# A change to a kernel

A Trainium2 kernel in raw Bass. Each change is traced through the code before it is run; then its result is given, and at the end why.

## The inputs

From the reference program:

~~~python
D_MODEL = 1024
BATCH = 1
SEQ = 256
DEPTH = 2
CHUNK = 64
N_MIXERS = 2
N_LAYERS_A = (DEPTH + N_MIXERS - 1) // N_MIXERS
N_LAYERS_B = DEPTH // N_MIXERS
CONV_A_WIDTH = 31
CONV_B_WIDTH = 3
N_GROUPS = 4
EXPERTS_PER_GROUP = 8
N_EXPERTS = N_GROUPS * EXPERTS_PER_GROUP
TOP_K = 2
D_EXPERT = D_MODEL // 2
ROUTE_BLOCK = 128
ALPHA = (2.0 * DEPTH) ** 0.25
BETA = (8.0 * DEPTH) ** -0.25
LN_EPS = 1e-5
HEAD_DIM = 64
ROPE_THETA = 10000.0
A_HEADS = 8
A_CONFIGS = ((128, 1), (512, 4), (2048, 16))
B_HEADS = 8
B_KV_HEADS = 2
B_WINDOW = 128
C_HEADS = 8
IDX_HEADS = 8
IDX_DIM = 64
TOPK_MAX = 256
QUERY_BLOCK = 128
BAND_BLOCK = 128
D_FF = 2816
DN_ALPHA = (2 * DEPTH) ** 0.25
DN_BETA = (8 * DEPTH) ** -0.25
A_W = A_HEADS * HEAD_DIM
B_QW = B_HEADS * HEAD_DIM
B_KW = B_KV_HEADS * HEAD_DIM
C_W = C_HEADS * HEAD_DIM
D_IN = sum(IN_SIZES)
_drawn_inputs = setup_inputs
def setup_inputs(seed=0):
    out = dict(first_inputs(seed))
    for name, value in second_inputs(seed + 1).items():
        if name != "x":
            out[name + "_2"] = value
    return out
def setup_inputs(seed=0):
    import zlib
    import numpy as np
    out = dict(_drawn_inputs(seed))
    spreads = {}
    factors = {'a_b_in': 6.142,
     'a_b_dw': 4.054,
     'a_ln_g': 15.743,
     'a_ln_b': 15.8,
     'a_b_out': 8.837,
     'r_b_group': 11.284,
     'r_b_expert': 7.376,
     'sink_b_2': 23.839,
     'mix_ln_b': 2.694,
     'ffn_ln_g': 2.783,
     'ffn_ln_b': 2.968}
    for name, (base, spread) in spreads.items():
        noise = np.random.default_rng([zlib.crc32(name.encode()), seed]).standard_normal(out[name].shape)
        drawn = base * np.exp(spread * noise) if base else spread * noise
        out[name] = __import__('jax').numpy.asarray(drawn.astype(out[name].dtype))
    for name, factor in factors.items():
        out[name] = (out[name] * factor).astype(out[name].dtype)
    return out
~~~

## The kernel

This version passes the check below. Parts that the changes do not touch are left out, as marked.

~~~python
from collections import namedtuple
from contextlib import ExitStack
import numpy as np
import concourse.bass as bass
from concourse import mybir
F32 = mybir.dt.float32
F32R = mybir.dt.float32r
U32 = mybir.dt.uint32
I32 = mybir.dt.int32
ALU = mybir.AluOpType
ACT = mybir.ActivationFunctionType
AX = mybir.AxisListType.X
P = 128
T = 256
D = 1024
KC = 8
# ... lines 17 to 20 left out
ALPHA = (2.0 * DEPTH) ** 0.25
# ... lines 22 to 25 left out
SLOT = 2048
NSLOT = 8
# ... lines 28 to 35 left out
SPAN = 256
# ... lines 37 to 42 stand in the diff
NVAL = 200
# ... lines 44 to 122 left out
    def mark(self, name, *label, by=1):
        if name not in self.sems:
            self.sems[name] = self.make(name)
        assert self.owner.setdefault(name, self.now) == self.now, (name, label)
        self.count[name] = self.count.get(name, 0) + by
        if self.blank:
            self.value[name, label] = self.count[name]
        assert self.value[name, label] >= self.count[name], (name, label)
        return self.sems[name], by
    def at(self, name, *label):
        if self.blank and (name, label) not in self.value:
            return None, 1
        assert self.value[name, label] > 0
        return self.sems[name], self.value[name, label]
# ... lines 137 to 149 left out
def hybrid_steps():
    out, ropes = [], []
    def raw():
        out.extend(("raw", name) for _, name in ropes if ("raw", name) not in out)
    def turn():
# ... lines 155 to 165 stand in the diff
    for f in range(2):
        proj("feat", ("k", f))
    first = [("feat", ("qi", f)) for f in range(4)] + [("vals",)] + [("feat", ("qc", f)) for f in range(4)]
    for n, step in enumerate(first):
# ... lines 170 to 183 left out
    def heads(br, fill):
# ... lines 185 to 189 left out
        def scores(j):
            turn()
            if j % 2 == 0:
                out.append(("scores", br, j // 2))
        if br == "c":
            scores(0)
# ... lines 196 to 207 stand in the diff
            if j < 3:
                scores(j + 1)
                if len(fill) > 1 and j < (1 if br == "a" else 2):
# ... lines 211 to 217 stand in the diff
                filler()
            if (br, j) == ("c", 3):
# ... lines 220 to 227 stand in the diff
                while fill:
# ... lines 229 to 241 left out
    for step in gates[7:] + branch("a"):
        proj(*step)
    return out
def program(nc, I, out):
    with ExitStack() as ctx:
        def sb(name, shape, dt=F32):
            return ctx.enter_context(nc.sbuf_tensor(name, shape, dt))
        sig = Signals(lambda name: ctx.enter_context(nc.semaphore(name)))
        mark, at = sig.mark, sig.at
        const = sb("const", [P, NCONST])
        ident = const[:, C_ID:C_ID + P]
        tri = const[:, C_TRI:C_TRI + P]
        i5 = const[:, C_I5:C_I5 + 512]
        ones = sb("ones", [P, P])
        ring = sb("ring", [P, NSLOT, SLOT])
        xa = sb("xa", [P, 2, D])
        vv = sb("vv", [P, 2, D])
# ... lines 259 to 277 left out
        small = sb("small", [P, 512])
# ... lines 279 to 289 left out
        YB = [ctx.enter_context(nc.psum_tensor(f"y{i}", [P, 512], F32)) for i in range(4)]
        WB = [ctx.enter_context(nc.psum_tensor(f"w{i}", [P, 512], F32)) for i in range(4)]
# ... lines 292 to 294 left out
        ca = small[:, 8:16]
# ... lines 296 to 321 left out
        cact = area(10496, KC, 32)
# ... lines 323 to 331 left out
        vh = zsp[:, :, :, :].rearrange("p a b t -> p (a b t)").rearrange("p (t d) -> p t d", t=2)
        vl = wsp[:, 0:2, 1, :]
# ... lines 334 to 338 left out
        oh_ = area(224, 2, 2, 32)
# ... lines 340 to 344 left out
        jk = area(504, 4, 32)
        oo = area(632, 2, 32)
        xg = area(768, 2, KC, SPAN)
        row_b = area(4864, D)
        Sg = wsp[:, 0:2, 0, 0:2 * SPAN].rearrange("p u (t n) -> p u t n", t=2)
# ... lines 350 to 371 left out
        va, vals = take(2, 512), take(2, NVAL)
# ... lines 373 to 375 left out
        raw, rot = take(2, T), take(2, T)
        gates = [take(KC, T), take(KC, T)]
        sm = take(4, 384)
        isc = take(384)
# ... lines 380 to 385 stand in the diff
        def col(name, i):
# ... lines 387 to 394 left out
        pieces, units, first = [], [], {}
# ... lines 396 to 411 left out
        def want_ada(l, cb, kc):
            wanted.append(("ada", l, cb, kc))
# ... lines 414 to 465 left out
        for kc in range(KC):
# ... lines 467 to 473 left out
        for kc in range(KC):
# ... lines 475 to 478 left out
        for kc in range(KC):
# ... lines 480 to 482 left out
        for f in range(KC):
            j, q = divmod(f, 2)
# ... lines 485 to 493 stand in the diff
        want_experts(1)
# ... lines 495 to 498 left out
        piece_of, unit_list = {}, [w for w in wanted if w[0] == "unit"]
# ... lines 500 to 515 left out
        for w in wanted:
# ... lines 517 to 521 left out
            elif w[0] == "ada":
# ... lines 523 to 529 stand in the diff
                src = I[("e_w_gate", "e_w_up")[u]][l, e_, 512 * g:512 * g + 512, :]
                piece_of[w] = len(pieces)
                assert len(pieces) % 2 == u
                pieces.append({"parts": [(lambda r: r, src.rearrange("(p k) n -> p (k n)", p=P))], "units": [],
# ... lines 534 to 581 left out
        later = ["ffn0"] + norms[norms.index("ffn1"):]
        h_bias = {"ffn0": ab_b[:, 1, :], "ffn1": colr("ffn_ln_b", 8, 8)}
        for l in range(DEPTH):
# ... lines 585 to 593 stand in the diff
# ... lines 594 to 635 left out
        def down_read(l, e_):
            return at("ring_read", "once", l, e_) if e_ in ONCE else at("ring_read", piece_of["down", l, e_, 1])
        def up_read(l, e_):
            return at("ring_read", piece_of["up", l, e_, 3])
# ... lines 640 to 645 stand in the diff
            return a.rearrange("p (g k q) -> p g k q", g=2, k=4)
        def by_two(a):
            return a.rearrange("p (q c) -> p q c", c=2)
        def sync_engine(sp):
# ... lines 650 to 696 left out
            for n, piece in enumerate(pieces):
# ... lines 698 to 714 left out
                if n == FIRST_ADA:
                    sp.dma_start(xa[:, :, :], I["x"][0].rearrange("(t p) d -> p t d", p=P)).then_inc(*mark("in_x", 0, by=16))
                if n >= NSLOT:
# ... lines 718 to 723 stand in the diff
                    sp.dma_start(view(ring[:, n % NSLOT, :]), src).then_inc(*mark(f"ring{n % NSLOT}", n, by=16))
                for l in range(DEPTH):
                    if n == piece_of["down", l, E - 1, 1] and not sig.blank:
# ... lines 727 to 733 left out
        def tensor_engine(pe):
            def ada(l, cb, kc):
                n = piece_of["ada", l, cb, kc]
                if kc == 0:
                    if (l, cb) == (0, 0):
# ... lines 739 to 747 stand in the diff
                for g in range(4):
# ... lines 749 to 754 stand in the diff
                    pe.wait_ge(*at("ada_col", 0, 0))
                elif (l, cb) == (1, 0):
                    pe.wait_ge(*at("a_u", KC - 1))
# ... lines 758 to 764 stand in the diff
            def spread(l, which, banks):
                pe.wait_ge(*at("ada_col", l, 1 + which))
# ... lines 767 to 800 left out
            def router(l, n):
# ... lines 802 to 813 left out
                for t in range(2):
                    o = YB[1 + t][:, 0:40]
                    for kc in range(KC):
                        if kc % 4 == 0:
# ... lines 818 to 823 stand in the diff
            def first_two_x(i):
                def product(u, w, h, start=False):
                    for kc in range(KC):
                        if u == 0 and w == 0 and kc % 2 == 0:
                            pe.wait_ge(*(hi_done if h is hh else lo_done)(kc // 2))
                        ins = pe.matmul(a_pair(0)[u], halves(i + u)[w][:, kc * P:(kc + 1) * P], h[:, kc, :], start=start and kc == 0,
                                        stop=h is hl and kc == KC - 1)
                    return ins
# ... lines 832 to 848 left out
            def keep_busy(bank, times):
                for _ in range(times):
                    pe.matmul(bank[:, 0:T], ident, vecs[:, 0:T], start=True, stop=True)
# ... lines 852 to 944 left out
            def out_rows(key, between=lambda k: None):
                i0 = first[key]
                kept = HELD if i0 + 3 in held else 0
                for k in range(KC - 3):
                    pe.wait_ge(*low_done(i0 + k))
                    pe.wait_ge(*at("z_hi", key, k))
                    pe.wait_ge(*at("z_lo", key, k))
                    (first_tokens if i0 + k in held else row)(k, KC, i0 + k, *z_tiles(key, k))
                    between(k)
                last_rows(key, KC, lambda k: i0 + k, lambda k: z_tiles(key, k), kept)
# ... lines 955 to 1022 left out
            def mixer_b():
                i0 = first["b"]
                for f in range(KC):
# ... lines 1026 to 1034 left out
                    b = WB[2 * f % 4 + 1]
# ... lines 1036 to 1073 stand in the diff
                    i = banks[0] % 4
                    banks[0] += 1
                    if i in freed:
                        pe.wait_ge(*at(*freed[i]))
                    freed[i] = (name, *label)
                    return WB[i]
                def gather(g, q):
# ... lines 1081 to 1098 stand in the diff
                    for h in range(2):
                        if e_ % GROUP == 0:
                            pe.wait_ge(*at("xg_s", l, g, 2 * h))
                            pe.wait_ge(*at("xg_v", l, g, 2 * h + 1))
# ... lines 1103 to 1133 left out
                def turn(e_):
                    i = e_ % 2
                    b = bank("he", l, e_)
                    pe.wait_ge(*at("hd", l, e_))
                    for c in range(2):
                        ins = pe.transpose(b[:, c * P:(c + 1) * P], hd[:, i, c * P:(c + 1) * P], ident)
                    ins.then_inc(*mark("hd_turned", l, e_))
                    if e_ % 2 == 0:
                        g, u, x0 = e_ // GROUP, (e_ // GROUP) % 2, CAP * (e_ % GROUP)
                        b = bank("ct", l, e_ // 2)
                        if e_ % GROUP == 0:
                            pe.wait_ge(*at("weighed", l, g, 1, 2))
                            pe.wait_ge(*at("same", 0))
                        for t in range(2):
                            pe.matmul(b[:, t * P:(t + 1) * P], Sg[:, u, t, x0:x0 + P], same[:, :], start=True, stop=True)
                        for t in range(2):
                            ins = pe.matmul(b[:, T:T + P], ones[:, :], Cg[:, u, t, x0:x0 + P], start=t == 0, stop=t == 1)
                        ins.then_inc(*mark("ct_turned", l, e_ // 2))
# ... lines 1152 to 1188 left out
                def spread_scale(h):
                    b = bank("row_made", h)
                    pe.wait_ge(*at("fold_b", 0))
                    for q in range(4):
# ... lines 1193 to 1203 stand in the diff
                    if l == 0 and e_ == 1:
                        ada_turn(1, 1)
# ... lines 1206 to 1481 left out
        def vector_engine(ve):
            def ada_col(l, cb):
                ve.wait_ge(*at("ada_turned", l, cb))
                src = ada_cols(l, cb)[:, :].rearrange("p (j g r) -> p j g r", j=4, g=4)[:, :, :, 0]
                dst = mcol[:, l, cb * 16:(cb + 1) * 16].rearrange("p (g j) -> p j g", g=4)
                ve.tensor_tensor(dst, src, colr("ada_b", 48 * l + 16 * cb, 16).rearrange("p (g j) -> p j g", g=4), ALU.add).then_inc(
                    *mark("ada_col", l, cb))
# ... lines 1489 to 1529 left out
                def low(u):
                    ve.wait_ge(*hi_done(u))
                    ve.tensor_tensor(hl[:, 2 * u:2 * u + 2, :], ht[:, u, :, :], hh[:, 2 * u:2 * u + 2, :].bitcast(F32),
                                     ALU.subtract).then_inc(*mark("h_lo_v", u))
# ... lines 1534 to 1542 left out
            def norm(n, gate):
# ... lines 1544 to 1546 left out
                def half(t, h):
# ... lines 1548 to 1550 left out
                    if (t, h) == (0, 0):
                        if nx >= 0:
                            ve.wait_ge(*x_done(norms[nx]))
                        else:
# ... lines 1555 to 1560 stand in the diff
                        ve.wait_ge(*at("w_used", last_unit(key)))
# ... lines 1562 to 1712 left out
            def rotary_tables():
# ... lines 1714 to 1732 left out
# ... lines 1733 to 1739 stand in the diff
                    ve.tensor_tensor(uB[:, f, 2:2 + T], WB[2 * f % 4][:, T:2 * T] if f else YB[1][:, 0:T], tmpB[:, f % 4, :],
                                     ALU.mult).then_inc(*mark("b_u", f))
                    if f in (1, 2):
                        for h in range(2):
# ... lines 1744 to 1751 stand in the diff
                    ve.tensor_scalar(zB[:, f, :], uB[:, f, 0:T], col("b_w_dw", f), None, ALU.mult).then_inc(*mark("b_conv", f, 0))
                    for i in (1, 2):
                        ve.wait_ge(*at("b_conv", f, i - 1))
# ... lines 1755 to 1766 stand in the diff
# ... lines 1767 to 1808 left out
                def both(t):
                    ve.wait_ge(*at("route_v", l, "oh0", t))
                    ve.wait_ge(*at("route_v", l, "oh1", t))
                    ve.scalar_tensor_tensor(oo[:, t, :], oh_[:, t, 0, :], 1.0, oh_[:, t, 1, :], ALU.mult, ALU.add).then_inc(
                        *mark("route_v", l, "oo", t))
                def negative(t, j):
                    ve.wait_ge(*at("route_v", l, ("gmax", "emax")[j], t))
# ... lines 1816 to 1823 stand in the diff
# ... lines 1824 to 1832 left out
                def choose(g, t):
                    u = g % 2
                    if g >= 2 and t == 0:
                        ve.wait_ge(*at("gathered", l, g - 2, 3))
                        ve.wait_ge(*at("ct_turned", l, 2 * (g - 2) + 1))
                    ve.wait_ge(*(at("route_v", l, "sg0", t) if g == 0 else at("route_v", l, f"sg{g}")))
                    ve.tensor_scalar(Sg[:, u, t, :], i5[:, 0:SPAN], sg[:, g, 2 * t:2 * t + 1], None, ALU.is_equal).then_inc(
# ... lines 1840 to 1846 stand in the diff
                    for name, after, make in (
                            ("w1", "e2", lambda t: ve.tensor_scalar(sc[:, t, 4:5], sc[:, t, 3:4], 1.0, None, ALU.add)),
# ... lines 1849 to 1894 left out
                choose(0, 0)
                for j in range(2):
# ... lines 1897 to 1907 stand in the diff
# ... lines 1908 to 1941 left out
                def gathered(g, q):
                    u = g % 2
                    ve.wait_ge(*at("gathered", l, g, q))
                    if g == 0:
                        ve.wait_ge(*at("route_s", "scale", l))
                    if g >= 2 and q == 1:
# ... lines 1948 to 1963 stand in the diff
                        i = e_ % 2
                        ve.wait_ge(*at("silu", l, e_))
                        b = bank_of(("up", e_))
# ... lines 1967 to 2102 left out
            def hybrid(key, l, n):
# ... lines 2104 to 2110 left out
                for s in steps:
# ... lines 2112 to 2185 left out
                    elif s[0] == "branch":
# ... lines 2187 to 2191 left out
                        for c in range(2):
# ... lines 2193 to 2200 left out
                            else:
# ... lines 2202 to 2209 stand in the diff
# ... lines 2210 to 2215 left out
                        ve.tensor_tensor(ol[:, j, :], bo[:, 0:256], oh[:, j, :].bitcast(F32), ALU.subtract).then_inc(
# ... lines 2217 to 2219 left out
# ... lines 2220 to 2226 stand in the diff
                    if c == 0:
# ... lines 2228 to 2237 left out
                if br == "b":
                    sk = sink[:, l, 2 * j:2 * j + 2, :].rearrange("p h t -> p (h t)")
                    ve.tensor_tensor(mx, mx, sk, ALU.max).then_inc(*mark("soft_v", key, br, j, "sink"))
                    ve.wait_ge(*at("soft_v", key, br, j, "sink"))
                ve.tensor_scalar(nmx, mx, -1.0, None, ALU.mult).then_inc(*mark("soft_v", key, br, j, "neg"))
                if br == "b":
# ... lines 2244 to 2249 stand in the diff
                    ve.wait_ge(*at("soft_v", key, br, j, "den"))
# ... lines 2251 to 2261 left out
            ve.tensor_copy(cact, ca.unsqueeze(2).to_broadcast([P, KC, 32])).then_inc(*mark("act_c", 0))
# ... lines 2263 to 2310 left out
        def scalar_engine(ac):
# ... lines 2312 to 2328 left out
            def to_feature_later(n):
                for t in range(2):
                    for f in range(KC):
                        ac.wait_ge(*at("n_turned", n, t, bank_end(n, t, f)))
                        ac.activation(hh[:, f, t * P:(t + 1) * P], turned_at(n, t, f), ACT.Identity, bias=h_bias[n][:, f:f + 1]).then_inc(
                            *mark("h_hi", n, t, f))
            def z_high(key, k, dst, src, *ready):
# ... lines 2336 to 2342 stand in the diff
            def mixer_a():
# ... lines 2344 to 2395 left out
                for f in range(KC):
# ... lines 2397 to 2400 left out
                    if f >= 2:
# ... lines 2402 to 2413 stand in the diff
                    ac.wait_ge(*at("w_used", i0 + 3 * f + 1))
                    ac.copy(tmpB[:, f % 4, :], (WB[2 * f % 4] if f else YB[0])[:, 0:T]).then_inc(*mark("b_raw", f))
# ... lines 2416 to 2419 left out
                        z_high("b_out", f - 1, z_tiles("b_out", f - 1)[0], zB[:, f - 1, :], "b_z", f - 1)
# ... lines 2421 to 2424 left out
            def moe(l, n):
                order = moe_banks(l)
                def bank_of(what):
                    return WB[order.index(what) % 4][:, :]
                def gathered(g, q):
                    u = g % 2
                    ac.wait_ge(*at("gathered", l, g, q))
                    if g == 0:
                        ac.wait_ge(*at("route_s", "scale", l))
                    if g >= 2 and q == 0:
# ... lines 2435 to 2441 stand in the diff
                        ac.wait_ge(*(down_read(l, 3) if name[0:3] == "mix" else x_done(f"mix{l}")))
                    ac.wait_ge(*at("scale_rows", name, v, h))
                    ac.activation(lnp[:, v, h * 512:(h + 1) * 512], bank_of((name, v, h)), ACT.Copy,
                                  scale=1.0 if name == "ffn1" else ALPHA).then_inc(*mark("ln_scaled", name, v, h))
# ... lines 2446 to 2543 left out
            def hybrid(key, l):
# ... lines 2545 to 2551 left out
                for s in steps:
# ... lines 2553 to 2592 left out
                    elif s[0] == "index":
                        ac.wait_ge(*at("idx_dots", key, s[1]))
                        for h in range(4 * s[1], 4 * s[1] + 4):
                            if h >= 2:
                                ac.wait_ge(*at("idx_sum", key, h - 2))
# ... lines 2598 to 2604 stand in the diff
                        ac.wait_ge(*at("soft_v", key, br, j, "neg"))
# ... lines 2606 to 2661 left out
        def pool_engine(po):
# ... lines 2663 to 2679 left out
            def mixer_a():
# ... lines 2681 to 2694 left out
# ... lines 2695 to 2714 stand in the diff
# ... lines 2715 to 2734 left out
            def hybrid(key, l):
# ... lines 2736 to 2738 left out
                for s in steps:
                    if s[0] == "raw":
# ... lines 2741 to 2744 left out
# ... lines 2745 to 2751 stand in the diff
# ... lines 2752 to 2781 left out
                hi, lo = z_tiles("b_out", f)
# ... lines 2783 to 2793 left out
        late_pe, late_ve, late_ac, late_dma, late_in, late_step = [
            ctx.enter_context(nc.semaphore("late_" + name)) for name in ("pe", "ve", "ac", "dma", "in", "step")]
# ... lines 2796 to 2799 left out
        for name, run in (("sp", sync_engine), ("pe", tensor_engine), ("ve", vector_engine), ("ac", scalar_engine), ("po", pool_engine)):
# ... lines 2801 to 2849 left out
~~~

## The check

Each version is built for the chip and then run in the instruction-level simulator with its race detector on. The run must end, and the outputs must be finite and agree with the reference within bounds. A version can fail by a data race, a semaphore race, a deadlock, NaN or inf, wrong values, a read of memory that it has not written, or a refusal by the build. The simulator fills memory that was never written with NaN and refuses most reads of bytes that still belong to an earlier tile.

## Change 1, to the kernel above

~~~diff
--- before.py
+++ after.py
@@ -37,6 +37,7 @@
 SEG = ((0, 128), (128, 384))
 ADA_ORDER = ((0, 1), (0, 2))
 ADA_AT = (0, 2, 4, 6, 8, 10, 12, 14, 16)
+ADA_V = (0, 0, 1, 2, 3, 5, 6, 7, 8)
 C_ID, C_INV, C_SAME, C_MA, C_MB, C_MC, C_IO, C_IG, C_TRI, C_I5 = 0, 128, 129, 161, 545, 929, 1313, 1345, 1377, 1505
 NFIRST = 161
 NCONST = 2017
@@ -155,11 +156,20 @@
         raw()
         out.extend(ropes)
         ropes.clear()
+    open_ = []
+    def divide():
+        out.extend(open_)
+        open_.clear()
+    def front(br, j):
+        out.append(("front", br, j))
+    def exps(br, j):
+        out.append(("exps", br, j))
+        open_.append(("divide", br, j))
     def proj(*step):
         out.append(step)
-        if step == ("va", 0):
-            raw()
-        else:
+        raw()
+        divide()
+        if step != ("va", 0):
             turn()
         if step[0] == "feat":
             ropes.append(("rope", step[1]))
@@ -196,12 +206,13 @@
         turn()
         proj(*fill.pop(0))
         raw()
-        out.append(("softmax", br, 0))
+        front(br, 0)
+        exps(br, 0)
         for j in range(4):
             if (br, j) == ("c", 0):
+                front(br, 1)
                 proj(*fill.pop(0))
-                raw()
-                out.append(("softmax", br, 1))
+                exps(br, 1)
                 points[0] -= 1
             elif (br, j) != ("a", 2):
                 filler()
@@ -211,7 +222,8 @@
                     proj(*fill.pop(0))
                     raw()
                 if (br, j) not in (("c", 0), ("b", 2)):
-                    out.append(("softmax", br, j + 1))
+                    front(br, j + 1)
+                    exps(br, j + 1)
             if (br, j) == ("a", 3):
                 proj("gate", 0, 6)
             else:
@@ -220,8 +232,11 @@
                 out.append(("scores", "b", 0, 0))
             out.append(("turned", br, j))
             if (br, j) == ("b", 2):
-                out.append(("softmax", br, 3))
-            turn()
+                front(br, 3)
+                exps(br, 3)
+                raw()
+            else:
+                turn()
             if br != "a" and j == 3:
                 out.append(("scores", "b", 0, 1) if br == "c" else ("scores", "a", 0))
             elif (br, j) == ("a", 2):
@@ -380,6 +395,7 @@
         pt = take(2, 384)
         maskc = take(384)
         stt = take(2, 2, 4)
+        ada_acc = vv[:, :, :].rearrange("p t d -> p (t d)")
         mT = vv[:, :, :].rearrange("p a (b t) -> p (a b) t", t=T)
         oh = zsp[:, :, 0, :]
         ol = zsp[:, :, 1, :]
@@ -485,9 +501,8 @@
             want_cols("b_in", I["b_w_in"][0], D + 256 * j, q)
             want_cols("b_in", I["b_w_in"][0], 2 * D + 256 * j, q)
             want_cols("b_in", I["b_w_in"][0], 256 * j, q)
-            if 1 <= f < 5:
-                for kc in range(2 * f - 2, 2 * f):
-                    want_ada(1, 2, kc)
+            for kc in range(ADA_V[f], ADA_V[f + 1]):
+                want_ada(1, 2, kc)
         want_stage("b_out")
         for k in range(KC):
             want_row("b_out", I["b_w_out"][0], k)
@@ -523,7 +538,7 @@
                 _, l, cb, kc = w
                 piece_of[w] = len(pieces)
                 pieces.append({"parts": [(lambda r: r, I["ada_w"][l, kc * P:(kc + 1) * P, cb * 2048:(cb + 1) * 2048])],
-                               "units": []})
+                               "units": [], "by_v": (l, cb) == (1, 2)})
             elif w[0] == "up":
                 _, l, e_, h = w
                 g, u = divmod(h, 2)
@@ -585,9 +600,9 @@
             for j in range(3):
                 h_bias[f"n{l}{j}"] = colr("ln_b_2", 8 * (3 * l + j), 8)
         def ada_sum(l, cb):
-            return YB[2] if (l, cb) == (0, 2) else YB[0]
+            return {(0, 2): YB[2], (1, 2): WB[1]}.get((l, cb), YB[0])
         def ada_cols(l, cb):
-            return {(0, 2): YB[3], (1, 0): WB[1]}.get((l, cb), YB[1])
+            return {(0, 2): YB[3], (1, 0): WB[1], (1, 2): WB[0]}.get((l, cb), YB[1])
         def shift_last(copy, r, g):
             f = KC - 1
             return copy(u4[32 * r:32 * r + 32, (f - CONV_V) % SHIFTED, g, :], uA[32 * g:32 * g + 32, f, r:r + UW])
@@ -640,6 +655,10 @@
         def gathers_at(e_):
             g = e_ // GROUP + 1
             return [(g, e_ % GROUP)] if g < E // GROUP else []
+        def first_rows(kc):
+            if kc in (1, 3):
+                return YB[1 + kc // 2][:, 0:SPAN]
+            return WB[kc // 2][:, SPAN * (kc % 2):SPAN * (kc % 2) + SPAN]
         def by_four(a):
             return a.rearrange("p (g q k) -> p g k q", g=2, k=4)
         def in_chunks(a):
@@ -718,6 +737,8 @@
                     if pieces[n - NSLOT]["units"]:
                         for i in pieces[n - NSLOT]["units"]:
                             sp.wait_ge(*low_done(i))
+                    elif pieces[n - NSLOT].get("by_v"):
+                        sp.wait_ge(*at("ada_added", n - NSLOT))
                     else:
                         sp.wait_ge(*at("ring_read", pieces[n - NSLOT].get("read", n - NSLOT)))
                 for view, src in piece["parts"]:
@@ -739,9 +760,6 @@
                         pe.wait_ge(*at("act_c", 0))
                     elif (l, cb) == (1, 1):
                         pe.wait_ge(*at("norm_v", "mix0", "gated", 0, 1))
-                    elif (l, cb) == (1, 2):
-                        pe.wait_ge(*at("act_c", 1))
-                        pe.wait_ge(*at("b_raw", 0))
                     elif (l, cb) != (0, 2):
                         pe.wait_ge(*at("ada_row", *{(0, 1): (0, 0), (1, 0): (0, 1)}[l, cb]))
                 pe.wait_ge(*at(f"ring{n % NSLOT}", n))
@@ -749,6 +767,12 @@
                     ins = pe.matmul(ada_sum(l, cb)[32 * g:32 * g + 32, :], cact[:, kc, :], ring[:, n % NSLOT, g * 512:(g + 1) * 512],
                                     start=kc == 0, stop=kc == KC - 1)
                 ins.then_inc(*mark("ring_read", n))
+            def ada_total():
+                pe.wait_ge(*at("ada_added", piece_of["ada", 1, 2, KC - 1]))
+                pe.wait_ge(*at("b_gate", 6))
+                for g in range(4):
+                    ins = pe.matmul(ada_sum(1, 2)[32 * g:32 * g + 32, :], ones[:, 0:32], ada_acc[:, g * 512:(g + 1) * 512], start=True, stop=True)
+                ins.then_inc(*mark("ring_read", "ada_v"))
             def ada_turn(l, cb):
                 pe.wait_ge(*at("ada_row", l, cb))
                 if (l, cb) == (0, 1):
@@ -758,7 +782,7 @@
                 elif (l, cb) == (1, 1):
                     pe.wait_ge(*at("route_v", 0, "fixed", 0))
                 elif (l, cb) == (1, 2):
-                    pe.wait_ge(*at("b_u", 0))
+                    pe.wait_ge(*at("b_u", 6))
                 for j in range(4):
                     ins = pe.transpose(ada_cols(l, cb)[:, j * P:(j + 1) * P], mrow[:, j * P:(j + 1) * P], ident)
                 ins.then_inc(*mark("ada_turned", l, cb))
@@ -818,6 +842,9 @@
                             pe.wait_ge(*at("route_s", "n_t", l, t, kc // 4))
                         ins = pe.matmul(o, n_t[:, t, kc, :], wr_n[:, kc, :], start=kc == 0, stop=kc == KC - 1)
                     ins.then_inc(*mark("route_pe", "logits", l, t))
+                if l == 0:
+                    for kc in range(2):
+                        ada(1, 1, kc)
                 pe.wait_ge(*at("route_v", l, "oo", 0))
                 pe.matmul(YB[3][:, 0:32], tri, oo[:, 0, :], start=True, stop=True).then_inc(*mark("route_pe", "ranks", l, 0))
                 router_scale(l)
@@ -1036,38 +1063,32 @@
                     if f >= 2:
                         pe.wait_ge(*at("b_gate", f - 2))
                     proj(b[:, 0:T], i0 + 3 * f + 2)
-                    if 1 <= f < 5:
-                        for kc in range(2 * f - 2, 2 * f):
-                            ada(1, 2, kc)
-                    if f == 6:
-                        ada_turn(1, 2)
                     if f == 3:
                         pe.wait_ge(*at("x_part", 1, 1))
                         spread(1, 0, YB[2:4])
                 pe.wait_ge(*at("gate_wide", 1, 0, 1))
-                pe.wait_ge(*at("ada_col", 1, 2))
-                out_rows("b_out")
+                def between(k):
+                    if k == 2:
+                        ada_total()
+                    elif k == 4:
+                        ada_turn(1, 2)
+                out_rows("b_out", between)
             def moe(l, n):
                 key = ("moe", l)
                 router(l, n)
                 b = YB[3]
                 if l == 0:
-                    for kc in range(2):
+                    for kc in range(2, 5):
                         ada(1, 1, kc)
                 else:
-                    keep_busy(WB[0], 3)
+                    keep_busy(WB[0], 1)
                 pe.wait_ge(*at("route_v", l, "oo", 1))
-                w = WB[1]
-                pe.matmul(w[:, 0:32], ones[:, :], oo[:, 0, :], start=True, stop=False)
-                pe.matmul(w[:, 0:32], tri, oo[:, 1, :], start=False, stop=True).then_inc(*mark("route_pe", "ranks", l, 1))
                 pe.wait_ge(*at("route_v", l, "rk1", 0))
-                pe.matmul(b[:, 64:96], ones[:, :], oo[:, 0, :], start=True, stop=False)
-                pe.matmul(b[:, 64:96], ones[:, :], oo[:, 1, :], start=False, stop=True).then_inc(*mark("route_pe", "counts", l))
+                pe.matmul(b[:, 32:64], ones[:, :], oo[:, 0, :], start=True, stop=False)
+                pe.matmul(b[:, 32:64], tri, oo[:, 1, :], start=False, stop=True).then_inc(*mark("route_pe", "ranks", l, 1))
                 if l == 0:
-                    for kc in range(2, 4):
+                    for kc in range(5, KC):
                         ada(1, 1, kc)
-                else:
-                    keep_busy(WB[0], 4)
                 banks = [0]
                 freed = {}
                 def bank(name, *label):
@@ -1081,18 +1102,43 @@
                     u = g % 2
                     b = bank("xg_v" if q % 2 else "xg_s", l, g, q)
                     if q == 0:
-                        pe.wait_ge(*at("chosen", l, g))
-                    if g == 0 and q == 3:
-                        pe.wait_ge(*at("route_s", "scale", l))
+                        pe.wait_ge(*at("chosen", l, g, "whole", 1))
                     for k in range(2):
                         kc = 2 * q + k
                         for t in range(2):
                             for j, a in enumerate((vh, vl)):
-                                if g == 0 and kc % 4 == 0:
-                                    pe.wait_ge(*(at("route_s", "v_hi", l, t, kc // 4) if j == 0 else at("v_lo", l, t, kc // 4)))
                                 ins = pe.matmul(b[:, SPAN * k:SPAN * k + SPAN], a[:, t, kc * P:(kc + 1) * P], Sg[:, u, t, :],
                                                 start=t == 0 and j == 0, stop=t == 1 and j == 1)
                     ins.then_inc(*mark("gathered", l, g, q))
+                def gather_first():
+                    for q in range(4):
+                        bank("xg_v" if q % 2 else "xg_s", l, 0, q)
+                    def product(kc, t, a, first=False, last=False):
+                        return pe.matmul(first_rows(kc), a[:, t, kc * P:(kc + 1) * P], Sg[:, 0, t, :], start=first, stop=last)
+                    def low(kc):
+                        for t in range(2):
+                            if kc % 4 == 0:
+                                pe.wait_ge(*at("v_lo", l, t, kc // 4))
+                            ins = product(kc, t, vl, last=t == 1)
+                        return ins
+                    for t in range(2):
+                        pe.wait_ge(*at("chosen", l, 0, "whole", t))
+                        for kc in (0, 1, 2, 3, 4, 6):
+                            if kc in (0, 4):
+                                pe.wait_ge(*at("route_s", "v_hi", l, t, kc // 4))
+                            if kc == 6:
+                                pe.wait_ge(*at("route_s", "scale", l))
+                            product(kc, t, vh, first=t == 0)
+                    for kc in (0, 1, 2, 3, 4, 6):
+                        ins = low(kc)
+                        if kc in (1, 3):
+                            ins.then_inc(*mark("gathered", l, 0, kc // 2))
+                    for kc in (5, 7):
+                        for t in range(2):
+                            product(kc, t, vh, first=t == 0)
+                        low(kc).then_inc(*mark("gathered", l, 0, kc // 2))
+                    pe.matmul(b[:, 64:96], ones[:, :], oo[:, 0, :], start=True, stop=False)
+                    pe.matmul(b[:, 64:96], ones[:, :], oo[:, 1, :], start=False, stop=True).then_inc(*mark("route_pe", "counts", l))
                 def up(e_):
                     g, u, x0 = e_ // GROUP, (e_ // GROUP) % 2, CAP * (e_ % GROUP)
                     b = bank("hd", l, e_)
@@ -1193,11 +1239,7 @@
                         c = 4 * h + q
                         ins = pe.matmul(b[:, q * P:(q + 1) * P], ab_b[:, 0, c:c + 1].to_broadcast([P, P]), ident, start=True, stop=True)
                     ins.then_inc(*mark("scale_rows", h))
-                for q in range(4):
-                    gather(0, q)
-                if l == 0:
-                    for kc in range(4, KC):
-                        ada(1, 1, kc)
+                gather_first()
                 for e_ in range(E + 3):
                     if e_ < E:
                         up(e_)
@@ -1555,6 +1597,8 @@
                             ve.wait_ge(*at("bias_v", 2))
                         if gate is None:
                             ve.wait_ge(*at("gate_wide", int(n[3]), 0, 1))
+                        if n == "mix1":
+                            ve.wait_ge(*at("ring_read", "ada_v"))
                     if (t, h) != (1, 1):
                         ve.wait_ge(*at("y_part", key, t, h))
                     else:
@@ -1733,7 +1777,16 @@
                 ve.tensor_scalar(cos[:, :], cos[:, :], -2.0, 1.0, ALU.mult, ALU.add).then_inc(*mark("angle", 10))
             def mixer_b():
                 i0 = first["b"]
-                ve.tensor_copy(cact, ca.unsqueeze(2).to_broadcast([P, KC, 32])).then_inc(*mark("act_c", 1))
+                def add_ada(kc):
+                    n = piece_of["ada", 1, 2, kc]
+                    ve.wait_ge(*at(f"ring{n % NSLOT}", n))
+                    if kc == 0:
+                        ve.wait_ge(*at("n_turned", "ffn0", 1, KC - 1))
+                        ve.tensor_scalar(ada_acc, ring[:, n % NSLOT, :], ca[:, 0:1], None, ALU.mult).then_inc(*mark("ada_added", n))
+                    else:
+                        ve.wait_ge(*at("ada_added", piece_of["ada", 1, 2, kc - 1]))
+                        ve.scalar_tensor_tensor(ada_acc, ring[:, n % NSLOT, :], ca[:, kc:kc + 1], ada_acc, ALU.mult, ALU.add).then_inc(
+                            *mark("ada_added", n))
                 for f in range(KC):
                     weight_lows(ve, i0 + 3 * f + 5)
                     ve.wait_ge(*at("b_raw", f))
@@ -1744,8 +1797,6 @@
                             new_x("ffn0", f - 1, h)
                     if f == 4:
                         spread(1, 0, None)
-                    if f == KC - 1:
-                        ada_col(1, 2)
                     ve.wait_ge(*at("b_u", f))
                     if f == 0:
                         ve.wait_ge(*at("b_pad", 0))
@@ -1755,12 +1806,15 @@
                         ve.scalar_tensor_tensor(zB[:, f, :], uB[:, f, i:i + T], col("b_w_dw", i * 8 + f), zB[:, f, :], ALU.mult,
                                                 ALU.add).then_inc(*mark("b_conv", f, i))
                     weight_lows(ve, i0 + min(3 * f + 6, 3 * KC + 2))
+                    for kc in range(ADA_V[f], ADA_V[f + 1]):
+                        add_ada(kc)
                     ve.wait_ge(*at("b_conv", f, 2))
                     ve.wait_ge(*at("b_gate", f))
                     ve.tensor_tensor(zB[:, f, :], zB[:, f, :], gbB[:, f, :], ALU.mult).then_inc(*mark("b_z", f))
                 for k in range(KC):
                     weight_lows(ve, first["b_out"] + min(k + AHEAD + 1, KC))
-                    if k == 3:
+                    if k == 6:
+                        ada_col(1, 2)
                         fold_mix(1)
             def moe(l, n):
                 def v(label, make):
@@ -1816,8 +1870,8 @@
                     ve.tensor_scalar(neg[:, t, j:j + 1], m8[:, t, j, 0:1], -1.0, None, ALU.mult).then_inc(*mark("route_v", l, f"neg{j}", t))
                 def rank(t, j):
                     ve.wait_ge(*at("route_pe", "ranks", l, t))
-                    b, i = (YB[3], WB[1])[t], 2 * t + j
-                    ve.tensor_tensor_reduce(jk[:, i, :], oh_[:, t, j, :], b[:, 0:32], 1.0, 0.0, ALU.mult, ALU.add,
+                    i = 2 * t + j
+                    ve.tensor_tensor_reduce(jk[:, i, :], oh_[:, t, j, :], YB[3][:, 32 * t:32 * t + 32], 1.0, 0.0, ALU.mult, ALU.add,
                                             rk[:, i:i + 1]).then_inc(*mark("route_v", l, f"rk{j}", t))
                 def slots(t):
                     two = slice(2 * t, 2 * t + 2)
@@ -1840,7 +1894,11 @@
                         *mark("chosen", l, g, t))
                     ve.wait_ge(*at("chosen", l, g, t))
                     ve.scalar_tensor_tensor(Sg[:, u, t, :], i5[:, 0:SPAN], sg[:, g, 2 * t + 1:2 * t + 2], Sg[:, u, t, :].bitcast(F32),
-                                            ALU.is_equal, ALU.add).then_inc(*mark("chosen", l, g))
+                                            ALU.is_equal, ALU.add).then_inc(*mark("chosen", l, g, "whole", t))
+                def row_low(t, h):
+                    ve.wait_ge(*at("route_s", "v_hi", l, t, h))
+                    ve.tensor_tensor(in_chunks(vl[:, t, :])[:, h, :, :], by_four(vv[:, t, :])[:, h, :, :],
+                                     in_chunks(vh[:, t, :].bitcast(F32))[:, h, :, :], ALU.subtract).then_inc(*mark("v_lo", l, t, h))
                 def slots_of(g):
                     v((f"sg{g}",), lambda: ve.tensor_scalar(sg[:, g, :], sg[:, 0, :], -float(SPAN) * g, None, ALU.add))
                 def token_weights():
@@ -1897,11 +1955,11 @@
                     rank(1, j)
                 slots(1)
                 choose(0, 1)
+                for h in range(2):
+                    for t in range(2):
+                        row_low(t, h)
                 done[0] = done[1] = "sg0"
                 prior[0] = ("sg0", 1)
-                slots_of(1)
-                for t in range(2):
-                    choose(1, t)
                 ve.wait_ge(*at("route_pe", "counts", l))
                 v(("cnt",), lambda: ve.tensor_copy(cnt[:, :], YB[3][:, 64:96]))
                 if l == 0:
@@ -1948,16 +2006,19 @@
                         ve.wait_ge(*at("ring_read", piece_of["up", l, GROUP * (g - 2) + GROUP - 1, 3]))
                     for k in range(2):
                         kc = 2 * q + k
-                        ve.tensor_scalar(xg[:, u, kc, :], bank_of(("gather", g, q))[:, SPAN * k:SPAN * k + SPAN],
+                        ve.tensor_scalar(xg[:, u, kc, :], first_rows(kc) if g == 0 else bank_of(("gather", g, q))[:, SPAN * k:SPAN * k + SPAN],
                                          ab[:, 2, kc:kc + 1], ab[:, 3, kc:kc + 1], ALU.mult, ALU.add).then_inc(*mark("xg_v", l, g, q))
                 order = moe_banks(l)
                 def bank_of(what):
                     return WB[order.index(what) % 4][:, :]
                 gathered(0, 1)
+                slots_of(1)
+                gathered(0, 3)
                 token_weights()
-                gathered(0, 3)
                 weigh(0, 0)
                 weigh(0, 1)
+                for t in range(2):
+                    choose(1, t)
                 other_slots()
                 for e_ in range(E + 3):
                     if e_ < E:
@@ -2202,8 +2263,10 @@
                                 ve.scalar_tensor_tensor(g, g, 1.0, bb, ALU.add, ALU.mult).then_inc(*mark("merged_v", key, br, f))
                     elif s[0] == "scores":
                         lows(3)
-                    elif s[0] == "softmax":
+                    elif s[0] == "front":
                         softmax(key, l, s[1], s[2])
+                    elif s[0] == "divide":
+                        softmax_end(key, s[1], s[2])
                     elif s[0] == "finish":
                         _, br, j = s
                         bo = WB[3]
@@ -2220,7 +2283,7 @@
             def softmax(key, l, br, j):
                 u = j % 2
                 mask = {"c": maskc, "b": const[:, C_MB:C_MB + 384], "a": const[:, C_MA:C_MA + 384]}[br]
-                mx, dn = stt[:, u, 0, :], stt[:, u, 1, :]
+                mx = stt[:, u, 0, :]
                 c = "cba".index(br) * 4 + j
                 for q in range(2):
                     ve.wait_ge(*at("scores", key, br, j // 2))
@@ -2244,6 +2307,11 @@
                     t4 = small[:, 176 + 4 * u:180 + 4 * u]
                     ve.wait_ge(*at("soft_v", key, br, j, "neg"))
                     ve.tensor_tensor(t4, nmx, sk, ALU.add).then_inc(*mark("soft_v", key, br, j, "t4"))
+            def softmax_end(key, br, j):
+                u = j % 2
+                dn = stt[:, u, 1, :]
+                if br == "b":
+                    t4 = small[:, 176 + 4 * u:180 + 4 * u]
                     ve.wait_ge(*at("soft_sink", key, br, j))
                     ve.wait_ge(*at("soft_e", key, br, j))
                     ve.tensor_tensor(dn, dn, t4, ALU.add).then_inc(*mark("soft_v", key, br, j, "den"))
@@ -2336,7 +2404,7 @@
                 ac.wait_ge(*at(*ready))
                 ac.copy(dst, src).then_inc(*mark("z_hi", key, k))
             def ada_row(l, cb):
-                ac.wait_ge(*at("ring_read", piece_of["ada", l, cb, KC - 1]))
+                ac.wait_ge(*(at("ring_read", "ada_v") if (l, cb) == (1, 2) else at("ring_read", piece_of["ada", l, cb, KC - 1])))
                 if (l, cb) != (0, 0):
                     ac.wait_ge(*at("ada_turned", *((l, cb - 1) if cb else (0, 2))))
                 ac.copy(mrow, ada_sum(l, cb)[:, :]).then_inc(*mark("ada_row", l, cb))
@@ -2402,12 +2470,12 @@
                         weight_highs(ac, first["a_out"] + f + 1)
             def weight_out(key):
                 for k in range(KC):
+                    if key == "b_out" and k == 3:
+                        ada_row(1, 2)
                     weight_highs(ac, first[key] + min(k + AHEAD + 1, KC))
             def mixer_b():
                 i0 = first["b"]
                 for f in range(KC):
-                    if f == 5:
-                        ada_row(1, 2)
                     weight_highs(ac, i0 + 3 * f + 4)
                     if f >= 4:
                         ac.wait_ge(*at("b_u", f - 4))
@@ -2435,7 +2503,7 @@
                         ac.wait_ge(*at("ring_read", piece_of["up", l, GROUP * (g - 2) + GROUP - 1, 3]))
                     for k in range(2):
                         kc = 2 * q + k
-                        ac.activation(xg[:, u, kc, :], bank_of(("gather", g, q))[:, SPAN * k:SPAN * k + SPAN], ACT.Identity,
+                        ac.activation(xg[:, u, kc, :], first_rows(kc) if g == 0 else bank_of(("gather", g, q))[:, SPAN * k:SPAN * k + SPAN], ACT.Identity,
                                       bias=ab[:, 3, kc:kc + 1], scale=ab[:, 2, kc:kc + 1]).then_inc(*mark("xg_s", l, g, q))
                 def norm_row(name, v, h):
                     if (v, h) == (0, 0):
@@ -2598,7 +2666,7 @@
                             ac.activation(sm[:, h % 2, :], YB[h % 4][:, 0:384], ACT.Relu).then_inc(*mark("idx_relu", key, h))
                     elif s[0] == "scores":
                         highs(3)
-                    elif s[0] == "softmax":
+                    elif s[0] == "exps":
                         _, br, j = s
                         u = j % 2
                         nmx, dn = small[:, 160 + 4 * u:164 + 4 * u], stt[:, u, 1, :]
@@ -2695,20 +2763,15 @@
                 po.tensor_tensor(rsd, var, nhalf.to_broadcast([P, 2]), ALU.pow).then_inc(*mark("a_rsd", 0))
                 for f in range(KC):
                     z_low("a_out", f, hl[:, f, :], sqA[:, f, :], hh[:, f, :])
-            def row_lows(l, n):
+            def row_factors(l, n):
                 for t in range(2):
                     po.wait_ge(*at("rstd", n, t))
                     po.tensor_scalar(nm[:, t:t + 1], mv[:, t, 0:1], rs[:, t:t + 1], -1.0, ALU.mult, ALU.mult).then_inc(*mark("shifted", n, t))
                     if t == 0:
                         norm_part(n, 1)
-                for t in range(2):
-                    for h in range(2):
-                        po.wait_ge(*at("route_s", "v_hi", l, t, h))
-                        po.tensor_tensor(in_chunks(vl[:, t, :])[:, h, :, :], by_four(vv[:, t, :])[:, h, :, :],
-                                         in_chunks(vh[:, t, :].bitcast(F32))[:, h, :, :], ALU.subtract).then_inc(*mark("v_lo", l, t, h))
             def moe(l, n):
                 norm_part(n, 0)
-                row_lows(l, n)
+                row_factors(l, n)
                 po.wait_ge(*at("he", l, 12))
                 po.wait_ge(*down_read(l, 9))
                 new_x("mix0" if l == 0 else "mix1")
@@ -2745,7 +2808,7 @@
                         if r >= 2:
                             po.wait_ge(*at("roped", key, ropes[r - r % 2 - 1]))
                         po.tensor_tensor(rot[:, r % 2, :], raw[:, r % 2, :], cos[:, :], ALU.mult).then_inc(*mark("roped_cos", key, s[1]))
-                    elif s[0] == "softmax":
+                    elif s[0] == "divide":
                         _, br, j = s
                         u = j % 2
                         rd = small[:, 192 + 4 * u:196 + 4 * u]
~~~

### Trace

1. The diff, in order.
- `ADA_V` is the piece schedule for `ada(1,2)`.
- `hybrid_steps`: "softmax" splits into "front", "exps" and "divide". Divides are flushed in `proj`.
- `ada_acc` is a [P,2048] view of `vv`.
- Pieces (1,2) now come one or two per `f`, released by `ada_added` ("by_v").
- `ada_sum(1,2)` becomes WB[1], `ada_cols(1,2)` WB[0].
- `first_rows` uses WB[0..3], YB[1] and YB[2].
- PE: `ada(1,2)` is replaced by `ada_total` with `ones`, and `ada_turn(1,2)` waits `b_u 6`. Both run inside `out_rows`.
- Router: `ada(1,1)` is redistributed, ranks 1 moves to YB[3][:,32:64], and counts moves behind the first gather. `gather_first` replaces four `gather(0,q)`.
- VE: norm mix1 waits `ada_v`; `add_ada` is added; `ada_col(1,2)` and `fold_mix` move to k=6. `row_low` moves from Pool to VE, and `slots_of`/`choose(1)` move later.
- ACT: `ada_row(1,2)` moves to k=3 of b_out, and `first_rows` is read.
- Pool: the low rows leave and "divide" is renamed.

2. Softmax steps. Trip (c,0): front 0, exps 0, front 1, `proj` emits divide 0, exps 1, turned 0. Trip j=1: `filler()` precedes turned 1. For a, j=2 skips the first filler, but the later `else` branch calls one before turned 2; by then divides 2 and 3 are both open and use u=0 and u=1. Every engine sees one list, so no cycle appears, if the left-out `filler` always projects. `dn` and `t4` are redefined in `softmax_end`, and its `soft_e` and `soft_sink` waits stay with it.

3. ADA_V loop. f=0: none; f=1: kc 0; f=2: 1; f=3: 2; f=4: 3 and 4; f=5: 5; f=6: 6; f=7: 7. That is eight pieces, as before, so the parity assertion on the "up" pieces is undisturbed. Does `weight_lows(ve, i0+3f+6)` before `add_ada` starve the ring? The b_in units take three pieces per two values of f, so unit 3(f+2) lies only a few pieces beyond ada(f), below NSLOT=8. No cycle.

4. PSUM in mixer_b. Unit f=6 has b = WB[12%4+1] = WB[1] and raw in WB[0]; f=7 uses WB[2] and WB[3]. `ada_total` waits `b_gate 6` and writes WB[1]. `ada_turn` waits `b_u 6`, which follows `b_raw 6`, and writes WB[0]. The four total matmuls go to four 32-partition quadrants, so each start flag clears only its own quadrant's bits (the Trainium skill, PSUM page). Removing `ada_col 1 2` before `out_rows` is covered: YB[0] and YB[1] of f=0 are read before `b_z 0`, hence before `z_hi 0`.

5. Order in b_out. PE rows 0 to 2, `ada_total`, rows 3 and 4, `ada_turn`. ACT at k=3 waits `ada_v`, issued after row 2. VE at k=6 waits `ada_turned`, after row 4, whose operands are prepared earlier. `range(KC-3)` reaches k=4, so `ada_turn` is issued. No deadlock.

6. `gather_first` banks. kc 0,2,4,6 open WB[0],WB[1],WB[2],WB[3] low halves; kc 1,3 open YB[1],YB[2]. That is six open groups in six banks. kc 5 and 7 start only after 4 and 6 are complete, and first_mm clears bits, not data (PSUM page), so the finished halves survive. The logits in YB[1] and YB[2] were read before the slots were chosen. `ada_turn(1,1)` writes YB[1] at e_=1, after `up(0)` waited `xg_s l 0 0`. Closed.

7. Ranks and counts. ranks 1 goes in YB[3][:,32:64] after `rk1 0`. Counts is issued after "whole 1", which follows both `rank(1,j)`, so VE is not in YB[3] then. Does VE waiting for counts block the gather? `row_low` and `choose(0,1)` are issued before that wait. `route_s scale` is produced on left-out lines; no printed line ties it to a VE step behind counts.

8. `row_low` on VE waits `v_hi` and writes `vl`; PE waits `v_lo` for (t, kc//4). The engine of the label `v_lo` moves wholly to VE, so the owner assertion in `mark` holds. All `in_chunks` and `by_four` views carry over.

9. Lifetime of `vv` as `ada_acc`. The first writer is `add_ada(0)` at f=1: `ve.tensor_scalar(ada_acc, ring..., ca[:, 0:1], ...)`. It covers all 2048 columns, both token halves, and its guard is `n_turned ffn0 1 7`, a PE reader. The later overwriter, norm mix1, waits `ada_v`. `ca` is small[:,8:16], eight columns, and was still read at this point by the removed copy to `cact`.

10. Who else still needs the ffn0 rows in `vv`? The same VE loop has `if f in (1, 2): for h in range(2): new_x("ffn0", f - 1, h)`. Trip f=1 makes x for t=0, both halves, and then `add_ada(0)` runs. Trip f=2 makes x for t=1. PE at f=3 waits `x_part 1 1`.

11. Does `new_x` read `vv`? Its body is left out. The printed lines say what `vv` holds: `row_low` forms `vl` as `vv` minus `vh`, and the gathered sum of `vh` and `vl` is only scaled and shifted per feature by `ab[:,2]` and `ab[:,3]`. So `vv` is the normalized row, at least for the moe norms. `lnp` holds the row-wide scale and shift, multiplied by ALPHA through `norm_row`. The residual in token-major form is therefore `vv` times scale plus shift into `xa`. `n_t` and `hh` are feature-major, so no printed token-major copy other than `vv` exists.

12. On that reading, at f=2 `vv[:,1,:]` holds ring times ca, columns 1024 to 2047 of the ada product, not the normalized rows of tokens 128 to 255. The write comes before the read in VE's queue, so on that reading this is a clobber. The bytes are written and finite, so no NaN arises. x for half the tokens goes into layer 1's residual wrong.

13. Weighing. The riskiest new access is `ada_acc` over `vv`. Its guard names only the transposes, while `new_x` for t=1 comes one trip later. The gather banks, the WB banks and the ring close on printed lines. The reservation is that the body of `new_x` is unseen; a different source there would let the version pass. The forecast is finite but wrong values.

Verdict before the run: it gives wrong values (chance of passing: 36 in 100).

### Result

The version passed the check.

## Why change 1 passed

A near version failed with a data race:

~~~text
PsumBankConflict: PSUM bank conflict (core 0): PE WRITE(w1) and the earlier DVE READ(w1) both use PSUM bank 5, partitions 0-31, and nothing orders them: the earlier instruction is DVE instruction #227 and engine PE is only synchronized with DVE instructions through #224.
Prior Instruction I-17423 : DVE TENSOR_TENSOR_REDUCE wait:S[route_pe]>=11 out=[dt.float32@arena_set+600:[[13312, 128], [1, 32]], dt.float32@arena_set+483:[[13312, 128], [1, 1]]] in=[dt.float32@arena_set+320:[[13312, 128], [1, 32]], dt.float32@w1_set:[[512, 128], [1, 32]], 0, 1] isa_opcode=174 verify=True op_name=TENSOR_TENSOR_REDUCE rd1_en=True subdim=0 shape=CustomDveShape.TTSS imm2=0.0 row=1 perf_max=0 stateful=False 
[cut]
~~~

From that version to this one (the hunks that bear on the fault; 3 others are left out):

~~~diff
--- before.py
+++ after.py
@@ -1080,10 +1084,7 @@
                     keep_busy(WB[0], 1)
                 pe.wait_ge(*at("route_v", l, "oo", 1))
-                w = WB[1]
-                pe.matmul(w[:, 0:32], ones[:, :], oo[:, 0, :], start=True, stop=False)
-                pe.matmul(w[:, 0:32], tri, oo[:, 1, :], start=False, stop=True).then_inc(*mark("route_pe", "ranks", l, 1))
                 pe.wait_ge(*at("route_v", l, "rk1", 0))
-                pe.matmul(b[:, 64:96], ones[:, :], oo[:, 0, :], start=True, stop=False)
-                pe.matmul(b[:, 64:96], ones[:, :], oo[:, 1, :], start=False, stop=True).then_inc(*mark("route_pe", "counts", l))
+                pe.matmul(b[:, 32:64], ones[:, :], oo[:, 0, :], start=True, stop=False)
+                pe.matmul(b[:, 32:64], tri, oo[:, 1, :], start=False, stop=True).then_inc(*mark("route_pe", "ranks", l, 1))
                 if l == 0:
                     for kc in range(5, KC):
@@ -1111,22 +1112,32 @@
                     ins.then_inc(*mark("gathered", l, g, q))
                 def gather_first():
-                    dsts = [bank("xg_v" if q % 2 else "xg_s", l, 0, q) for q in range(4)]
+                    for q in range(4):
+                        bank("xg_v" if q % 2 else "xg_s", l, 0, q)
+                    def product(kc, t, a, first=False, last=False):
+                        return pe.matmul(first_rows(kc), a[:, t, kc * P:(kc + 1) * P], Sg[:, 0, t, :], start=first, stop=last)
+                    def low(kc):
+                        for t in range(2):
+                            if kc % 4 == 0:
+                                pe.wait_ge(*at("v_lo", l, t, kc // 4))
+                            ins = product(kc, t, vl, last=t == 1)
+                        return ins
                     for t in range(2):
                         pe.wait_ge(*at("chosen", l, 0, "whole", t))
-                        for kc in range(KC):
-                            if kc % 4 == 0:
+                        for kc in (0, 1, 2, 3, 4, 6):
+                            if kc in (0, 4):
                                 pe.wait_ge(*at("route_s", "v_hi", l, t, kc // 4))
                             if kc == 6:
                                 pe.wait_ge(*at("route_s", "scale", l))
-                            o = dsts[kc // 2][:, SPAN * (kc % 2):SPAN * (kc % 2) + SPAN]
-                            pe.matmul(o, vh[:, t, kc * P:(kc + 1) * P], Sg[:, 0, t, :], start=t == 0 and kc % 2 == 0, stop=False)
-                    for kc in range(KC):
+                            product(kc, t, vh, first=t == 0)
+                    for kc in (0, 1, 2, 3, 4, 6):
+                        ins = low(kc)
+                        if kc in (1, 3):
+                            ins.then_inc(*mark("gathered", l, 0, kc // 2))
+                    for kc in (5, 7):
                         for t in range(2):
-                            if kc % 4 == 0:
-                                pe.wait_ge(*at("v_lo", l, t, kc // 4))
-                            o = dsts[kc // 2][:, SPAN * (kc % 2):SPAN * (kc % 2) + SPAN]
-                            ins = pe.matmul(o, vl[:, t, kc * P:(kc + 1) * P], Sg[:, 0, t, :], start=False, stop=t == 1)
-                        if kc % 2:
-                            ins.then_inc(*mark("gathered", l, 0, kc // 2))
+                            product(kc, t, vh, first=t == 0)
+                        low(kc).then_inc(*mark("gathered", l, 0, kc // 2))
+                    pe.matmul(b[:, 64:96], ones[:, :], oo[:, 0, :], start=True, stop=False)
+                    pe.matmul(b[:, 64:96], ones[:, :], oo[:, 1, :], start=False, stop=True).then_inc(*mark("route_pe", "counts", l))
                 def up(e_):
                     g, u, x0 = e_ // GROUP, (e_ // GROUP) % 2, CAP * (e_ % GROUP)
@@ -1860,6 +1871,6 @@
                 def rank(t, j):
                     ve.wait_ge(*at("route_pe", "ranks", l, t))
-                    b, i = (YB[3], WB[1])[t], 2 * t + j
-                    ve.tensor_tensor_reduce(jk[:, i, :], oh_[:, t, j, :], b[:, 0:32], 1.0, 0.0, ALU.mult, ALU.add,
+                    i = 2 * t + j
+                    ve.tensor_tensor_reduce(jk[:, i, :], oh_[:, t, j, :], YB[3][:, 32 * t:32 * t + 32], 1.0, 0.0, ALU.mult, ALU.add,
                                             rk[:, i:i + 1]).then_inc(*mark("route_v", l, f"rk{j}", t))
                 def slots(t):
~~~

The riskiest place is the early start of `gather_first`. Of VectorE's choosing steps it waits only for `at("chosen", l, 0, "whole", 0)` before the t=0 products (its other waits there, `v_hi` and `scale`, are on `route_s`), while VectorE goes on to `rank(1, j)`.

In the near version `rank(1, j)` read WB[1], and `dsts[1]` was WB[1] too. The message gives the collision: a PE write to w1 against DVE #227, a TENSOR_TENSOR_REDUCE reading w1, with PE synchronized only through #224. The PE instruction is not printed; likely it is the kc=2 product of t=0.

This version takes the ranks out of w1. PE writes them to `b[:, 32:64]` in YB[3], and `rank` reads `YB[3][:, 32 * t:32 * t + 32]`. `first_rows` never uses YB[3]. The counts share that bank, so they moved behind the wait for "whole", 1, which VectorE marks after both `rank(1, j)`.

The rule comes from the message and from the Trainium skill's PSUM page: two engines may not be in one bank and quadrant at once, whatever the columns.

In the original kernel the gather waited for `at("chosen", l, g)`, whose value covers both t. That protected w1.

On a chip. No chip run of this version is shown, and a pass in the simulator leaves that open.

The trace in hindsight. Step 11 went wrong. It took `new_x("ffn0", f - 1, h)` to read `vv`, because "no printed token-major copy other than `vv` exists". Printed lines show what `vv` holds for the routed gather, not what `new_x` reads, and `xa` is another token-major [P, 2, D] buffer. Step 12 built its clobber on that reading. Printed support covered only the `n_turned` guard and the `ada_v` wait; the pass shows the values agree.

Step 6 checked the gather banks against one another and against the logits, but never asked who last read WB[1]. Step 7 noted YB[3] without saying why the ranks had to leave WB[1]. The printed `(YB[3], WB[1])[t]` beside a wait for "whole", 0 shows it.

Step 6 also closes YB[2] loosely. Products of t=0 write it before the slots of t=1 are chosen; what covers the t=1 logits is PE's earlier wait for `at("route_v", l, "oo", 1)`, whose inputs are the one-hots of t=1.

Step 2 also miscounts the open divides, without effect on the verdict. If `filler` always projects, as that step assumes, the one before turned 1 has already flushed divide 2, so only divide 3 is open at (a, 2).

To carry over. When a wait for both halves is split so that the first half's matmuls start early, list for each destination PSUM bank the other engine's reads that only the second half's wait covered. Do not base a clobber on what an unprinted helper is supposed to read.
